# A change to a kernel

A Trainium2 kernel in Tile for eight cores. Each change is traced through the code before it is run; then its result is given, and at the end why.

## The inputs

From the reference program:

~~~python
D_MODEL = 1024
BATCH = 1
SEQ = 256
DEPTH = 2
GRID_W = 64
N_META = 16
HEAD_DIM = 64
N_Q_HEADS = D_MODEL // HEAD_DIM
N_KV_HEADS = 4
GROUP = N_Q_HEADS // N_KV_HEADS
QKV_WIDTH = (N_Q_HEADS + 2 * N_KV_HEADS) * HEAD_DIM
Q_BLOCK = 128
ROPE_AXIS = HEAD_DIM // 2
ROPE_THETA = 10000.0
D_RNN = D_MODEL
N_RG_BLOCKS = 4
RG_BW = D_RNN // N_RG_BLOCKS
CONV_W = 4
CONV_LEFT = 2
RG_C = 8.0
D_FF = 2816
N_ATTN = (DEPTH + 1) // 2
N_REC = DEPTH // 2
NORM_EPS = 1e-6
kernel_name = "hybrid_gqa_rglru_macaron_encoder"
_drawn_inputs = setup_float32
def setup_float32(seed: int = 0) -> dict:
    key = jax.random.key(0)
    ks = jax.random.split(key, 20)
    nrm = lambda k, shape, fan_in: jax.random.normal(k, shape, jnp.float32) * (fan_in ** -0.5)
    a0 = jax.random.uniform(ks[14], (N_REC, 2, D_RNN), jnp.float32, 0.9, 0.999)
    return {
        "x": jax.random.normal(ks[0], (BATCH, SEQ, D_MODEL), jnp.float32),
        "meta_tokens": jax.random.normal(ks[1], (N_META, D_MODEL), jnp.float32),
        "norm_gains": 1.0 + 0.05 * jax.random.normal(ks[2], (DEPTH, 6, D_MODEL), jnp.float32),
        "ffn_w_in": nrm(ks[3], (DEPTH, 2, D_MODEL, 2 * D_FF), D_MODEL),
        "ffn_w_out": nrm(ks[4], (DEPTH, 2, D_FF, D_MODEL), D_FF),
        "attn_w_qkv": nrm(ks[5], (N_ATTN, D_MODEL, QKV_WIDTH), D_MODEL),
        "attn_q_gain": 1.0 + 0.05 * jax.random.normal(ks[6], (N_ATTN, HEAD_DIM), jnp.float32),
        "attn_k_gain": 1.0 + 0.05 * jax.random.normal(ks[7], (N_ATTN, HEAD_DIM), jnp.float32),
        "attn_w_o": nrm(ks[8], (N_ATTN, N_Q_HEADS * HEAD_DIM, D_MODEL), N_Q_HEADS * HEAD_DIM),
        "rec_w_in": nrm(ks[9], (N_REC, D_MODEL, 2 * D_RNN), D_MODEL),
        "rec_conv_w": nrm(ks[10], (N_REC, CONV_W, D_RNN), CONV_W),
        "rec_conv_b": 0.01 * jax.random.normal(ks[11], (N_REC, D_RNN), jnp.float32),
        "rec_gate_w": nrm(ks[12], (N_REC, 2, 2, N_RG_BLOCKS, RG_BW, RG_BW), RG_BW),
        "rec_gate_b": 0.01 * jax.random.normal(ks[13], (N_REC, 2, 2, D_RNN), jnp.float32),
        "rec_lambda": jnp.log(a0) - jnp.log1p(-a0),
        "rec_w_out": nrm(ks[15], (N_REC, D_RNN, D_MODEL), D_RNN),
    }
def setup_float32(seed=0):
    import zlib
    import numpy as np
    out = dict(_drawn_inputs(seed))
    spreads = {}
    factors = {'rec_conv_b': 4.296, 'rec_gate_b': 34.252}
    for name, (base, spread) in spreads.items():
        noise = np.random.default_rng([zlib.crc32(name.encode()), seed]).standard_normal(out[name].shape)
        drawn = base * np.exp(spread * noise) if base else spread * noise
        out[name] = __import__('jax').numpy.asarray(drawn.astype(out[name].dtype))
    for name, factor in factors.items():
        out[name] = (out[name] * factor).astype(out[name].dtype)
    return out
def setup_inputs():
    return {k: jnp.asarray(v).astype(jnp.bfloat16) for k, v in setup_float32(0).items()}
~~~

## The kernel

This version passes the check below.

~~~python
import ml_dtypes
import numpy as np
import concourse.bass as bass
from concourse import mybir
AF = mybir.ActivationFunctionType
ALU = mybir.AluOpType
BF = mybir.dt.bfloat16
F32 = mybir.dt.float32
W = [12, 11, 11]
NC = len(W)
T = [8 * w for w in W]
OFF = [sum(T[:i]) for i in range(NC)]
L = 272
EPS = 1e-6
MT = [0, 128, 224]
def input_shard_spec():
    every = ("core_a", "core_b", "hbm")
    return {
        "ffn_w_out": (None, None, every, None),
        "attn_w_o": (None, every, None),
        "rec_w_out": (None, every, None),
        "rec_gate_w": (None, None, None, ("core_a", "core_b"), None, "hbm"),
    }
def _tables():
    inv = 1.0 / (10000.0 ** (np.arange(0, 32, 2, dtype=np.float32) / 32.0))
    n = np.arange(256)
    row = np.concatenate([np.zeros(16), n // 64]).astype(np.float32)
    col = np.concatenate([np.zeros(16), n % 64]).astype(np.float32)
    theta = np.concatenate([row[:, None] * inv, col[:, None] * inv], axis=-1).astype(np.float32)
    cos = np.tile(np.cos(theta).T, (4, 1)).astype(np.float32)
    sin = np.tile(np.sin(theta).T, (4, 1)).astype(np.float32)
    mats = np.zeros((128, 9, 128), np.float32)
    mats[:, 0] = np.eye(128)
    mats[:, 1] = 1.0 / 1024
    mats[:, 2] = 1.0
    rot = np.zeros((64, 64), np.float32)
    for i in range(32):
        rot[i + 32, i] = -1.0
        rot[i, i + 32] = 1.0
    blk = np.full((64, 64), 1.0 / 64)
    for h in range(2):
        s = slice(64 * h, 64 * h + 64)
        mats[s, 3, s] = blk
        mats[s, 4, s] = rot
        mats[0:64, 5, s] = blk
        mats[0:64, 6, s] = np.eye(64)
        mats[0:64, 7, s] = rot
    return np.stack([cos, sin], 1), mats.reshape(128, -1).astype(ml_dtypes.bfloat16)
def kernel(tc, ins, outs):
    nc = tc.nc
    out = outs[0]
    cs_np, mats_np = _tables()
    cs_dr = nc.inline_tensor(np.ascontiguousarray(cs_np.reshape(128, -1)), name="rope_tab")
    mats_dr = nc.inline_tensor(mats_np, name="mats_tab")
    pid = nc.sync.partition_id()
    with (
        tc.sbuf_pool(name="per", bufs=1) as per,
        tc.sbuf_pool(name="wk", bufs=1) as wk,
        tc.psum_pool(name="ps", bufs=2) as pp,
        tc.tile_pool(name="dr", bufs=1, space=bass.MemoryType.DRAM) as drp,
    ):
        def psum(tag, dt=F32):
            return pp.tile([128, 512 if dt == F32 else 1024], dt, tag=tag, name=tag, bufs=2 if tag in ("o", "s", "ga") else 1)
        dma = nc.sync.dma_start
        mats = per.tile([128, 9, 128], BF, name="mats")
        rows = per.tile([96, 128], BF, name="rows")
        rows2 = per.tile([18, 128], BF, name="rows2")
        XT = [per.tile([T[c], 1024], BF, name=f"xt{c}") for c in range(NC)]
        x, meta = ins["x"], ins["meta_tokens"]
        mats3 = mats_dr[:, :].rearrange("p (a b) -> p a b", a=9)
        adma = nc.scalar.dma_start
        adma(out=XT[0][16:T[0], :], in_=x[0, 0:T[0] - 16, :])
        adma(out=XT[0][0:16, :], in_=meta[:, :])
        adma(out=mats[:, 0:2, :], in_=mats3[:, 0:2, :])
        dma(out=rows[:], in_=ins["norm_gains"][:, :, :].rearrange("l i (f d) -> (l i f) d", d=128))
        WI, WO = {}, {}
        feed = []
        DEP = mybir.DependencyInfo(mybir.DependencyClass.Sync, mybir.DependencyReason.DATA)
        def tick(ins, n=1):
            for _ in range(n):
                if feed:
                    ds = feed.pop(0)()
                    for d in ds if isinstance(ds, list) else [ds]:
                        tc.add_manual_dep(d.ins, ins.ins.name, DEP)
        def add_wi(l, f, n=2, first=False):
            t = per.tile([128, 8, 2, 352], BF, name=f"wi{l}{f}")
            src = ins["ffn_w_in"][l, f].rearrange("(k p) n -> p k n", p=128)
            for gu in range(2):
                for k in range(0, 8, n):
                    feed.append(lambda k=k, gu=gu: dma(out=t[:, k:k + n, gu, :], in_=src[:, k:k + n, bass.ds(pid * 352 + gu * 2816, 352)]))
            WI[l, f] = t
        def add_wo(l, f):
            t = per.tile([128, 3, 1024], BF, name=f"wo{l}{f}")
            src = ins["ffn_w_out"][l, f]
            for k in range(2):
                feed.append(lambda k=k: dma(out=t[:, k, :], in_=src[128 * k:128 * k + 128, :]))
            nc.gpsimd.memset(t[0:32, 2, :], 0.0)
            feed.append(lambda: dma(out=t[32:128, 2, :], in_=src[256:352, :]))
            WO[l, f] = t
        nc.scalar.preload_act_table_set("natural_log_exp_and_others")
        def load_x(c):
            feed.append(lambda: dma(out=XT[c][:], in_=x[0, OFF[c] - 16:OFF[c] - 16 + T[c], :]))
        add_wi(0, 0)
        load_x(1)
        feed.insert(4, feed.pop())
        add_wo(0, 0)
        load_x(2)
        feed.insert(11, feed.pop())
        for d in feed:
            d()
        feed.clear()
        sel = [per.tile([128, w], BF, name=f"sel{w}") for w in (12, 11)]
        for t in sel:
            w = t.shape[1]
            dma(out=t[:], in_=mats_dr[:, bass.ds(pid * w, w)])
        SEL = [sel[0], sel[1], sel[1]]
        own = pid * 128
        half = pid % 2
        oth = ((pid // 2) * 2 + (1 - half)) * 128
        kvh = (pid // 2) * 64
        cw, cb = ins["rec_conv_w"], ins["rec_conv_b"]
        dma(out=rows2[16:17, :].rearrange("a (b c) -> a b c", b=2), in_=ins["attn_q_gain"][:, :].unsqueeze(1).to_broadcast([1, 2, 64]))
        dma(out=rows2[17:18, :].rearrange("a (b c) -> a b c", b=2), in_=ins["attn_k_gain"][:, :].unsqueeze(1).to_broadcast([1, 2, 64]))
        dma(out=rows2[0:4, :], in_=cw[0, :, bass.ds(own, 128)])
        dma(out=rows2[4:5, :], in_=cb[:, bass.ds(own, 128)])
        dma(out=rows2[5:7, :], in_=ins["rec_lambda"][0, :, bass.ds(own, 128)])
        dma(out=rows2[7:11, :], in_=ins["rec_gate_b"][0, :, :, bass.ds(own, 128)].rearrange("a b c -> (a b) c"))
        dma(out=rows2[11:15, :], in_=cw[0, :, bass.ds(oth, 128)])
        dma(out=rows2[15:16, :], in_=cb[:, bass.ds(oth, 128)])
        def F(out, in_):
            feed.append(lambda: dma(out=out, in_=in_))
        F(mats[:, 2:9, :], mats3[:, 2:9, :])
        wqkv = per.tile([128, 8, 256], BF, name="wqkv")
        qsrc = ins["attn_w_qkv"][0].rearrange("(k p) n -> p k n", p=128)
        for k in range(0, 8, 4):
            F(wqkv[:, k:k + 4, 0:128], qsrc[:, k:k + 4, bass.ds(own, 128)])
        F(wqkv[:, :, 128:192], qsrc[:, :, bass.ds(kvh + 1024, 64)])
        F(wqkv[:, :, 192:256], qsrc[:, :, bass.ds(kvh + 1280, 64)])
        cs = per.tile([128, 2, L], F32, name="cs")
        F(cs[:], cs_dr[:, :].rearrange("p (a b) -> p a b", a=2))
        w_o = per.tile([128, 1024], BF, name="w_o")
        F(w_o[:], ins["attn_w_o"][0])
        add_wi(0, 1)
        add_wo(0, 1)
        add_wi(1, 0)
        add_wo(1, 0)
        wr = per.tile([128, 8, 384], BF, name="wr")
        rsrc = ins["rec_w_in"][0].rearrange("(k p) n -> p k n", p=128)
        for i, o in enumerate((own, own + 1024, oth + 1024)):
            for k in range(0, 8, 4):
                F(wr[:, k:k + 4, 128 * i:128 * i + 128], rsrc[:, k:k + 4, bass.ds(o, 128)])
        wg = per.tile([128, 2, 4, 128], BF, name="wg")
        gsrc = ins["rec_gate_w"][0, :, :, 0].rearrange("a b i j -> i (a b) j")
        F(wg[:, 0], gsrc[bass.ds(half * 128, 128)])
        F(wg[:, 1], gsrc[bass.ds((1 - half) * 128, 128)])
        wro = per.tile([128, 1024], BF, name="wro")
        F(wro[:], ins["rec_w_out"][0])
        add_wi(1, 1)
        add_wo(1, 1)
        ident = mats[:, 0, :]
        mean1 = mats[:, 1, :]
        ones = mats[:, 2, :]
        eps = per.tile([128, 1], F32, name="eps")
        nc.vector.memset(eps[:], EPS)
        one = per.tile([128, 1], F32, name="one")
        nc.vector.memset(one[:], 1.0)
        tiny = per.tile([128, 1], F32, name="tiny")
        nc.vector.memset(tiny[:], 1e-18)
        G = per.tile([128, 96], F32, name="G")
        G2 = per.tile([128, 18], F32, name="G2")
        GP = per.tile([128, 96], F32, name="GP")
        QZ = per.tile([128, 2, L], BF, name="QZ")
        KD = per.tile([128, L], BF, name="KD")
        nc.gpsimd.memset(QZ[:], 0.0)
        V = per.tile([128, NC, 2, 128], BF, name="V")
        nc.gpsimd.memset(V[:], 1.0)
        WT = per.tile([128, 512], BF, name="WT")
        nc.vector.memset(WT[:], 0.0)
        def warm(n, tag="o"):
            p = psum(tag)
            for _ in range(n):
                nc.tensor.matmul(p[:], WT[:, 0:128], WT[:], start=True, stop=True)
        def gain(i, c, n=None):
            return G[:, 8 * i:8 * i + 8].unsqueeze(2).to_broadcast([128, 8, W[c]])
        def gpost(i, c):
            return GP[:, 8 * i:8 * i + 8].unsqueeze(2).to_broadcast([128, 8, W[c]])
        XN = [per.tile([128, 8, 8, W[c]], BF, name=f"xn{c}") for c in range(NC)]
        SEND = [per.tile([128, 8, 8, W[c]], BF, name=f"send{c}") for c in range(NC)]
        RECV = [per.tile([128, 8, 8, W[c]], BF, name=f"recv{c}") for c in range(NC)]
        FIN = [drp.tile([8, W[c], 1024], BF, name=f"fin{c}") for c in range(NC)]
        HR = [per.tile([128, 8, W[c]], F32, name=f"hr{c}") for c in range(NC)]
        def rsqrt(o, i, scale=1.0, n=128):
            ln = wk.tile(list(o.shape), F32, tag=f"ln{o.shape[-1]}_{len(o.shape)}", name="ln")
            nc.scalar.activation(ln[:], i, AF.Ln, bias=eps[:n], scale=scale)
            return nc.scalar.activation(o, ln[:], AF.Exp, scale=-0.5)
        X0 = [per.tile([128, 8, T[c]], BF, name=f"x0{c}") for c in range(NC)]
        def gains():
            pt = psum("o", BF)
            nc.tensor.transpose(pt[:, 0:96], rows[:], ident[0:96, 0:96])
            nc.vector.tensor_copy(G[:], pt[:, 0:96])
        def half_gains():
            nc.vector.tensor_copy(GP[:], G[:, 0:96])
            for l in range(2):
                for i in (1, 5):
                    s = slice(8 * (6 * l + i), 8 * (6 * l + i) + 8)
                    nc.vector.tensor_scalar_mul(GP[:, s], GP[:, s], 0.5)
        DGX = [per.tile([128, 128], BF, name=f"dgx{c}") for c in range(NC)]
        SS, PN = {}, {}
        def first_stats(c):
            n = T[c]
            junk = wk.tile([128, 1024], BF, tag="junk", name="junk")
            ss = wk.tile([128, 2], F32, tag=f"ss{c}", name="ss")
            rr = wk.tile([128, 1], F32, tag=f"rr{c}", name="rr")
            nc.scalar.activation(junk[:n, 0:512], XT[c][:, 0:512], AF.Square, accum_out=ss[:n, 0:1])
            nc.vector.tensor_tensor_reduce(junk[:n, 512:1024], XT[c][:, 512:1024], XT[c][:, 512:1024], 1.0 / 1024, EPS,
                                           ALU.mult, ALU.add, accum_out=ss[:n, 1:2])
            if c == 0:
                gains()
            SS[c] = ss, rr
        def first_rstd(c):
            n = T[c]
            ss, rr = SS[c]
            nc.scalar.activation(rr[:n], ss[:n, 0:1], AF.Ln, bias=ss[:n, 1:2], scale=1.0 / 1024)
            nc.scalar.activation(rr[:n], rr[:n], AF.Exp, scale=-0.5)
            nc.vector.tensor_scalar_mul(DGX[c][:n, :n], ident[0:n, 0:n], rr[:n])
        def first_norm(c):
            n = T[c]
            PN[c] = []
            for h in range(2):
                pt = psum("s")
                for f in range(4):
                    g = 4 * h + f
                    nc.tensor.matmul(pt[:, f * n:(f + 1) * n], XT[c][:, 128 * g:128 * g + 128], DGX[c][:n, :n], start=True, stop=True)
                PN[c].append(pt)
        def first_gain(c):
            n = T[c]
            for h, pt in enumerate(PN.pop(c)):
                nc.vector.tensor_tensor(X0[c][:, 4 * h:4 * h + 4, :], pt[:, 0:4 * n].rearrange("p (f t) -> p f t", f=4),
                                        G[:, 4 * h:4 * h + 4].unsqueeze(2).to_broadcast([128, 4, n]), ALU.mult)
        def residual(c):
            pt = psum("s")
            pw = 16
            for f in range(8):
                nc.tensor.matmul(pt[:, pw * f:pw * f + W[c]], XT[c][:, 128 * f:128 * f + 128], SEL[c][0:T[c], :], start=True, stop=True)
            nc.vector.tensor_copy(HR[c][:], pt[:, 0:8 * pw].rearrange("p (f w) -> p f w", f=8)[:, :, 0:W[c]])
        nsem = NC * 13
        with tc.collective(
            replica_groups=[list(range(8))],
            shared_outs=[t[:] for t in XN + RECV + FIN],
            sems=nsem,
        ) as cc:
            sems = list(cc.sems)
            def send_out(c):
                s = sems.pop()
                inc = cc.remote_dma_broadcast_einops(
                    RECV[c][:].rearrange("p r f w -> p r (f w)"),
                    SEND[c][:].rearrange("p r f w -> p r (f w)"),
                    remote_sem=s, rearrange="R p S f -> S p R f")
                cc.wait_inc(s, inc, acquire=[RECV[c][:]])
            def gather(c, src):
                s = sems.pop()
                inc = cc.remote_dma_broadcast_einops(
                    XN[c][:].rearrange("p r f w -> p r (f w)"),
                    src[:].rearrange("p f w -> p (f w)"),
                    remote_sem=s, repeat="R p f -> S p R f")
                cc.wait_inc(s, inc, acquire=[XN[c][:]])
            def evict(c, po, f0, nf, eng):
                dst = SEND[c][:, :, f0:f0 + nf, :].rearrange("p r f w -> p f r w")
                src = po[:, 0:nf * T[c]].rearrange("p (f r w) -> p f r w", f=nf, r=8)
                if eng == 0:
                    nc.scalar.copy(dst, src)
                else:
                    nc.vector.tensor_copy(dst, src)
            def params():
                pt = psum("o", BF)
                nc.tensor.transpose(pt[:, 0:18], rows2[:], ident[0:18, 0:18])
                nc.vector.tensor_copy(G2[:], pt[:, 0:18])
                nc.vector.memset(G2[64:128, 17:18], 1.0)
            class Item:
                pass
            def out_piece(it, g):
                c = it.c
                n = T[c]
                po = psum("o")
                for f, k in [(f, k) for ks in ((0, 1), (2,)) for f in range(4) for k in ks if k < len(it.rhs)]:
                        mm = nc.tensor.matmul(po[:, f * n:(f + 1) * n], it.lhs(k, 4 * g + f), it.rhs[k],
                                              start=(f == 0 and k == 0), stop=(f == 3 and k == len(it.rhs) - 1))
                evict(c, po, 4 * g, 4, getattr(it, "ev", (0, 1))[g])
                if g == 1:
                    send_out(c)
            def red_piece(it):
                c = it.c
                w, n = W[c], T[c]
                pm = psum(getattr(it, "rtag", "s"))
                m = pm[:, 0:n]
                for r in range(8):
                    nc.tensor.matmul(m, ident, RECV[c][:, r].rearrange("p f w -> p (f w)"), start=(r == 0), stop=(r == 7))
                m3 = m.rearrange("p (f w) -> p f w", f=8)
                it.sq = wk.tile([128, 8, w], BF, tag=f"sq{c}", name="sq")
                nc.scalar.activation(it.sq[:], m3, AF.Square)
                it.gm = wk.tile([128, 8, w], F32, tag=f"gm{c}", name="gm")
                nc.vector.tensor_tensor(it.gm[:], m3, gpost(it.ipost, c), ALU.mult)
            def t1_piece(it):
                c = it.c
                w = W[c]
                p1 = psum("s")
                for f in range(8):
                    nc.tensor.matmul(p1[:, 0:w], mean1, it.sq[:, f, :], start=(f == 0), stop=(f == 7))
                r1 = wk.tile([128, w], F32, tag=f"r1{c}", name="r1")
                rsqrt(r1[:], p1[:, 0:w])
                t = wk.tile([128, 8, w], F32, tag=f"t{c}", name="t")
                nc.vector.tensor_tensor(t[:], it.gm[:], r1[:].unsqueeze(1).to_broadcast([128, 8, w]), ALU.mult)
                it.xs = wk.tile([128, 8, w], BF, tag=f"xs{c}", name="xs")
                if it.inext is None:
                    it.xs = wk.tile([128, w, 8], BF, tag=f"xf{c}", name="xf")
                    nc.vector.tensor_tensor(it.xs[:].rearrange("p w f -> p f w"), HR[c][:], t[:], ALU.add)
                    return
                nc.vector.tensor_tensor(HR[c][:], HR[c][:], t[:], ALU.add)
            def t1b_piece(it):
                c = it.c
                w = W[c]
                if it.inext is None:
                    return
                it.sq2 = wk.tile([128, 8, w], BF, tag=f"sq2{c}", name="sq2")
                nc.scalar.activation(it.sq2[:], HR[c][:], AF.Square)
                it.hg = wk.tile([128, 8, w], F32, tag=f"hg{c}", name="hg")
                nc.vector.tensor_tensor(it.hg[:], HR[c][:], gain(it.inext, c), ALU.mult)
            def t2_piece(it):
                c = it.c
                w = W[c]
                if it.inext is None:
                    finish(c, it.xs)
                    return
                p2 = psum("s")
                for f in range(8):
                    nc.tensor.matmul(p2[:, 0:w], mean1, it.sq2[:, f, :], start=(f == 0), stop=(f == 7))
                r2 = wk.tile([128, w], F32, tag=f"r2{c}", name="r2")
                rsqrt(r2[:], p2[:, 0:w])
                nc.vector.tensor_tensor(it.xs[:], it.hg[:], r2[:].unsqueeze(1).to_broadcast([128, 8, w]), ALU.mult)
                gather(c, it.xs)
            def do(it, piece):
                k = piece[0]
                if k == "W":
                    warm(int(piece[1:]))
                elif k == "O":
                    out_piece(it, int(piece[1]))
                elif k == "R":
                    red_piece(it)
                elif k == "N":
                    first_norm(int(piece[1]))
                elif k == "n":
                    first_gain(int(piece[1]))
                elif k == "q":
                    first_rstd(int(piece[1]))
                elif k == "H":
                    residual(int(piece[1]))
                elif k == "Q":
                    first_stats(int(piece[1]))
                elif piece == "Ta":
                    t1_piece(it)
                elif piece == "Tb":
                    t1b_piece(it)
                elif piece == "T2":
                    t2_piece(it)
                else:
                    it.main(piece)
            def ffn_item(l, f, c, ipost, inext):
                it = Item()
                it.c, it.ipost, it.inext = c, ipost, inext
                n = T[c]
                wi, wo = WI[l, f], WO[l, f]
                xin = (lambda k: X0[c][:, k, :]) if (l, f) == (0, 0) else (lambda k: XN[c][:, :, k, :])
                act = wk.tile([128, 3 * n], BF, tag=f"act{c}", name="act")
                if c == 2 and f == 0:
                    it.ev = (0, 0)
                it.lhs = lambda k, fb: wo[:, k, 128 * fb:128 * fb + 128]
                it.rhs = [act[:, k * n:(k + 1) * n] for k in range(3)]
                it.ps = {}
                def main(piece):
                    gu, m = piece[0], int(piece[1])
                    if m == 0 or piece == "G2":
                        p = psum({"G0": "ga", "G2": "gb", "U0": "u"}[piece])
                        it.ps[gu] = it.ps.get(gu, []) + [p]
                    p = it.ps[gu][-1]
                    q = 0 if piece == "G2" else m
                    for k in range(8):
                        mm = nc.tensor.matmul(p[:, q * n:(q + 1) * n], wi[:, k, "GU".index(gu), MT[m]:MT[m] + 128], xin(k),
                                              start=(k == 0), stop=(k == 7))
                    if piece == "U0" and (l, f, c) != (0, 0, 0):
                        tick(mm, 4)
                    A, B = slice(0, 2 * n), slice(2 * n, 3 * n)
                    if piece == "G0":
                        it.sg = wk.tile([128, 3 * n], F32, tag=f"sg{c}", name="sg")
                        it.s2 = wk.tile([128, 3 * n], F32, tag=f"s2{c}", name="s2")
                    sg, s2 = it.sg, it.s2
                    if piece == "G1":
                        nc.scalar.activation(sg[:, A], p[:, 0:2 * n], AF.Exp, scale=-1.0)
                    elif piece == "G2":
                        nc.scalar.activation(sg[:, B], p[:, 0:n], AF.Exp, scale=-1.0)
                    elif piece == "U0":
                        for h, q, m in ((A, it.ps["G"][0], 2 * n), (B, it.ps["G"][1], n)):
                            nc.scalar.activation(sg[:, h], sg[:, h], AF.Ln, bias=one[:])
                            nc.scalar.activation(sg[:, h], sg[:, h], AF.Exp, scale=-1.0)
                            nc.vector.tensor_tensor(s2[:, h], sg[:, h], q[:, 0:m], ALU.mult)
                    elif piece == "U2":
                        nc.vector.tensor_tensor(act[:, A], s2[:, A], p[:, 0:2 * n], ALU.mult)
                        nc.vector.tensor_tensor(act[:, B], s2[:, B], p[:, B], ALU.mult)
                it.main = main
                return it
            def attn_in_item(c):
                it = Item()
                it.c = c
                n, o = T[c], OFF[c]
                def main(piece):
                    if piece == "I0":
                        it.pq = psum("ga")
                        it.sq = wk.tile([128, 2 * n], BF, tag=f"asq{c}", name="asq")
                        it.qk = wk.tile([128, 2, n], BF, tag=f"aqk{c}", name="aqk")
                        for m in range(2):
                            for k in range(8):
                                mm = nc.tensor.matmul(it.pq[:, m * n:(m + 1) * n], wqkv[:, k, 128 * m:128 * m + 128], XN[c][:, :, k, :],
                                                      start=(k == 0), stop=(k == 7))
                        tick(mm, 2)
                    qk, sq = it.qk, it.sq
                    if piece == "P1":
                        nc.scalar.activation(qk[:, 1], it.pq[:, n:2 * n], AF.Copy, scale=G2[:, 17:18])
                        nc.scalar.activation(qk[:, 0], it.pq[:, 0:n], AF.Copy, scale=G2[:, 16:17])
                        nc.scalar.activation(sq[:], it.pq[:, 0:2 * n], AF.Square)
                    elif piece == "p1":
                        it.pr = pr = psum(("u", "gb")[c % 2])
                        nc.tensor.matmul(pr[:, n:2 * n], mats[:, 6, :], qk[:, 1], start=True, stop=True)
                        nc.tensor.matmul(pr[:, 3 * n:4 * n], mats[:, 7, :], qk[:, 1], start=True, stop=True)
                        nc.tensor.matmul(pr[:, 0:n], ident, qk[:, 0], start=True, stop=True)
                        nc.tensor.matmul(pr[:, 2 * n:3 * n], mats[:, 4, :], qk[:, 0], start=True, stop=True)
                        po = psum("o")
                        it.pss = pss = po[:, 0:2 * n]
                        it.pv = pv = po[:, 256:320].bitcast(BF)
                        nc.tensor.matmul(pss[:, 0:n], mats[:, 3, :], sq[:, 0:n], start=True, stop=True)
                        nc.tensor.matmul(pss[:, n:2 * n], mats[:, 5, :], sq[:, n:2 * n], start=True, stop=True)
                        nc.tensor.transpose(pv[0:n, 0:128], qk[:, 1], ident)
                    elif piece == "P2":
                        it.rr = rr = wk.tile([128, 2 * n], F32, tag=f"arr{c}", name="arr")
                        rsqrt(rr[:], it.pss)
                        it.a = a = wk.tile([128, 2, n], F32, tag=f"aa{c}", name="aa")
                        b = wk.tile([128, 2, n], F32, tag=f"ab{c}", name="ab")
                        cosb = cs[:, 0, o:o + n].unsqueeze(1).to_broadcast([128, 2, n])
                        sinb = cs[:, 1, o:o + n].unsqueeze(1).to_broadcast([128, 2, n])
                        pr4 = it.pr[:, 0:4 * n].rearrange("p (a b n) -> p a b n", a=2, b=2)
                        nc.vector.tensor_tensor(a[:], pr4[:, 0], cosb, ALU.mult)
                        nc.vector.tensor_tensor(b[:], pr4[:, 1], sinb, ALU.mult)
                        nc.vector.tensor_tensor(a[:], a[:], b[:], ALU.add)
                    elif piece == "P3":
                        a, rr, pv = it.a, it.rr, it.pv
                        nc.vector.tensor_tensor(KD[:, o:o + n], a[:, 1], rr[:, n:2 * n], ALU.mult)
                        for h in range(2):
                            s = slice(64 * h, 64 * h + 64)
                            nc.vector.tensor_tensor(QZ[s, h, o:o + n], a[s, 0], rr[s, 0:n], ALU.mult)
                        for h in range(2):
                            nc.scalar.copy(V[0:n, c, h, 64 * h:64 * h + 64], pv[0:n, 64:128])
                        it.pv = it.pss = it.pr = it.pq = None
                it.main = main
                return it
            def core_item(c):
                it = Item()
                it.c, it.ipost, it.inext = c, 3, 4
                n, o = T[c], OFF[c]
                ob = wk.tile([128, n], BF, tag=f"ob{c}", name="ob")
                it.lhs = lambda k, fb: w_o[:, 128 * fb:128 * fb + 128]
                it.rhs = [ob[:]]
                it.dg, it.e, it.mx = [], [], []
                def main(piece):
                    h = int(piece[1])
                    if piece[0] == "S":
                        pS = psum("g" + "ab"[h])
                        mm = nc.tensor.matmul(pS[0:n, 0:L], QZ[:, h, o:o + n], KD[:], start=True, stop=True)
                        tick(mm)
                        mx = wk.tile([128, 1], F32, tag=f"mx{h}{c}", name="mx")
                        nc.vector.reduce_max(mx[0:n], pS[0:n, 0:L], axis=mybir.AxisListType.X)
                        it.mx.append(mx)
                    elif piece[0] == "D":
                        mx = it.mx[h]
                        dg = wk.tile([128, 128], BF, tag=f"dg{h}{c}", name="dg")
                        nc.vector.tensor_scalar(dg[0:n, 0:n], ident[0:n, 0:n], mx[0:n], -1.0, ALU.mult, ALU.mult)
                        it.dg.append(dg)
                    elif piece[0] == "E":
                        pT = psum("uo"[h])
                        e = wk.tile([128, NC, n], BF, tag=f"pt{h}{c}", name="pt")
                        for kc in range(NC):
                            nk, ok = T[kc], OFF[kc]
                            d = pT[0:nk, kc * n:(kc + 1) * n]
                            nc.tensor.matmul(d, KD[:, ok:ok + nk], QZ[:, h, o:o + n], start=True, stop=False)
                            mm = nc.tensor.matmul(d, ones[0:n, 0:nk], it.dg[h][0:n, 0:n], start=False, stop=True)
                        nc.scalar.activation(e[0:T[0], 0, :], pT[0:T[0], 0:n], AF.Exp, scale=0.125)
                        nc.scalar.activation(e[0:T[1], 1:3, :], pT[0:T[1], n:3 * n].rearrange("p (a n) -> p a n", a=2), AF.Exp, scale=0.125)
                        it.e.append(e)
                    else:
                        po = psum("s")
                        for h in range(2):
                            for kc in range(NC):
                                nk = T[kc]
                                mm = nc.tensor.matmul(po[:, h * n:(h + 1) * n], V[0:nk, kc, h, :], it.e[h][0:nk, kc, :], start=(kc == 0), stop=(kc == NC - 1))
                        rc = wk.tile([128, n], F32, tag=f"orc{c}", name="orc")
                        for h in range(2):
                            a, b = slice(64 * h, 64 * h + 64), slice(64 - 64 * h, 128 - 64 * h)
                            nc.scalar.activation(rc[a], po[b, h * n:(h + 1) * n], AF.Ln)
                        nc.scalar.activation(rc[:], rc[:], AF.Exp, scale=-1.0)
                        for h in range(2):
                            a = slice(64 * h, 64 * h + 64)
                            nc.vector.tensor_tensor(ob[a], rc[a], po[a, h * n:(h + 1) * n], ALU.mult)
                it.main = main
                return it
            DG = per.tile([128, 8, 128], BF, name="DG")
            c4 = per.tile([128, 2], F32, name="c4")
            nc4 = per.tile([128, 2], F32, name="nc4")
            nc8 = per.tile([128, 2], F32, name="nc8")
            hb = per.tile([128, 4], F32, name="hb")
            la = per.tile([128, 2], F32, name="la")
            XR = per.tile([128, 2, L + 3], BF, name="XR")
            XC = per.tile([128, 2, L], BF, name="XC")
            GE = per.tile([128, L], F32, name="GE")
            TG = per.tile([128, 4, L], F32, name="TG")
            TA = per.tile([128, 2, L], F32, name="TA")
            AA = per.tile([128, 2, L], F32, name="AA")
            BB = per.tile([128, 2, L], F32, name="BB")
            SQ = per.tile([128, 2, L], F32, name="SQ")
            HS = per.tile([128, 2, L], F32, name="HS")
            Y = per.tile([128, L], BF, name="Y")
            def rec_lam():
                lam = G2[:, 5:7]
                nc.scalar.activation(la[:], lam, AF.Abs)
                nc.scalar.activation(la[:], la[:], AF.Exp, scale=-1.0)
                nc.scalar.activation(la[:], la[:], AF.Ln, bias=one[:])
                nc.scalar.activation(c4[:], lam, AF.Relu, scale=-1.0)
            def rec_setup(c):
                if c == 0:
                    for j in range(4):
                        nc.vector.tensor_scalar_mul(DG[:, j, :], ident, G2[:, j:j + 1])
                elif c == 1:
                    for j in range(4):
                        nc.vector.tensor_scalar_mul(DG[:, 4 + j, :], ident, G2[:, 11 + j:12 + j])
                else:
                    nc.vector.tensor_tensor(c4[:], c4[:], la[:], ALU.add)
                    nc.vector.tensor_scalar_mul(c4[:], c4[:], 4.0)
                    nc.vector.tensor_scalar_mul(nc4[:], c4[:], -1.0)
                    nc.vector.tensor_scalar_mul(nc8[:], c4[:], -2.0)
                    nc.vector.tensor_scalar_mul(hb[:], G2[:, 7:11], 0.5)
                    nc.gpsimd.memset(XR[:, :, 0:2], 0.0)
                    nc.gpsimd.memset(XR[:, :, L + 2:L + 3], 0.0)
            GR = per.tile([128, L], F32, name="GR")
            def rec_in_item(c):
                it = Item()
                it.c = c
                n, o = T[c], OFF[c]
                def main(piece):
                    i = int(piece[1])
                    if i == 0:
                        it.p = psum("ga")
                    elif i == 2:
                        it.p = psum("s")
                    m = (1, 2, 0)[i]
                    for k in range(8):
                        mm = nc.tensor.matmul(it.p[:, m * n:(m + 1) * n], wr[:, k, 128 * m:128 * m + 128], XN[c][:, :, k, :],
                                              start=(k == 0), stop=(k == 7))
                    tick(mm)
                    if m == 2:
                        nc.vector.tensor_copy(XR[:, :, 2 + o:2 + o + n], it.p[:, n:3 * n].rearrange("p (a n) -> p a n", a=2))
                    elif m == 0:
                        nc.vector.tensor_copy(GR[:, o:o + n], it.p[:, 0:n])
                it.main = main
                return it
            rng = [(0, T[0] + T[1] - 1), (T[0] + T[1] - 1, L)]
            GT = per.tile([128, L], F32, name="GT")
            def rec_conv(c):
                a, b = rng[c]
                n = b - a
                p = psum(("u", "gb")[c])
                for i in range(2):
                    for j in range(4):
                        nc.tensor.matmul(p[:, i * n:(i + 1) * n], DG[:, 4 * i + j, :], XR[:, i, a + j:b + j], start=(j == 0), stop=(j == 3))
                for i in range(2):
                    nc.vector.tensor_scalar_add(XC[:, i, a:b], p[:, i * n:(i + 1) * n], G2[:, (4, 15)[i]:(5, 16)[i]])
            def rec_gate(c):
                a, b = rng[c]
                n = b - a
                qs = [psum("o"), psum("o")]
                for g in (0, 2, 1, 3):
                    for i in range(2):
                        nc.tensor.matmul(qs[g % 2][:, (g // 2) * n:(g // 2 + 1) * n], wg[:, i, g, :], XC[:, i, a:b], start=(i == 0), stop=(i == 1))
                for g in (0, 2, 1, 3):
                    nc.scalar.activation(TG[:, g, a:b], qs[g % 2][:, (g // 2) * n:(g // 2 + 1) * n], AF.Tanh, scale=0.5, bias=hb[:, g:g + 1])
            def rec_s(c):
                a, b = rng[c]
                for d in range(2):
                    nc.vector.tensor_scalar(AA[:, d, a:b], TG[:, 2 * d, a:b], c4[:, d:d + 1], c4[:, d:d + 1], ALU.mult, ALU.add)
            def rec_tau():
                nc.scalar.activation(TA[:], AA[:], AF.Tanh)
                nc.scalar.activation(SQ[:], AA[:], AF.Exp, scale=-2.0)
                nc.vector.scalar_tensor_tensor(SQ[:], SQ[:], 1.0, TA[:], ALU.add, ALU.mult)
            def rec_gelu1(a, b):
                nc.vector.tensor_tensor(GT[:, a:b], GR[:, a:b], GR[:, a:b], ALU.mult)
                nc.vector.tensor_scalar(GT[:, a:b], GT[:, a:b], 0.044715, 1.0, ALU.mult, ALU.add)
                nc.vector.tensor_tensor(GT[:, a:b], GT[:, a:b], GR[:, a:b], ALU.mult)
            def rec_gelu2():
                nc.scalar.activation(GT[:], GT[:], AF.Tanh, scale=0.7978845608028654)
            def rec_gelu3():
                nc.vector.scalar_tensor_tensor(GE[:], GT[:], 1.0, GR[:], ALU.add, ALU.mult)
            def rec_u(c):
                a, b = rng[c]
                for d in range(2):
                    nc.vector.scalar_tensor_tensor(BB[:, d, a:b], TG[:, 2 * d + 1, a:b], 1.0, XC[:, 0, a:b], ALU.add, ALU.mult)
            def rec_ab():
                for d in range(2):
                    nc.scalar.activation(SQ[:, d], SQ[:, d], AF.Sqrt)
                nc.scalar.preload_act_table_set("natural_log_exp_and_others")
                nc.vector.tensor_tensor(BB[:, 0, :], BB[:, 0, :], SQ[:, 0, :], ALU.mult)
                nc.vector.tensor_tensor_scan(HS[:, 0, :], AA[:, 0, :], BB[:, 0, :], 0.0, ALU.mult, ALU.add)
                nc.gpsimd.tensor_tensor(BB[:, 1, :], BB[:, 1, :], SQ[:, 1, :], ALU.mult)
            def rec_item(c):
                it = Item()
                it.c, it.ipost, it.inext = c, 9, 10
                it.ev = (0, 0) if c else (0, 1)
                it.lhs = lambda k, fb: wro[:, 128 * fb:128 * fb + 128]
                a, b = OFF[c], OFF[c] + T[c]
                it.rhs = [Y[:, a:b]]
                def main(piece):
                    rv = lambda t: t[:, 1, a:b][:, ::-1]
                    nc.vector.tensor_tensor_scan(rv(HS), rv(AA), rv(BB),
                                                 0.0 if c == NC - 1 else HS[:, 1, b:b + 1], ALU.mult, ALU.add)
                    hs = wk.tile([128, T[c]], F32, tag=f"hs{c}", name="hs")
                    nc.vector.tensor_tensor(hs[:], HS[:, 0, a:b], HS[:, 1, a:b], ALU.add)
                    nc.vector.scalar_tensor_tensor(Y[:, a:b], hs[:], 0.25, GE[:, a:b], ALU.mult, ALU.mult)
                it.main = main
                return it
            late = []
            def finish(c, xs):
                w = W[c]
                ot = wk.tile([8 * w, 128], BF, tag=f"ot{c}", name="ot")
                pt = psum("gb", BF)
                nc.tensor.transpose(pt[0:8 * w, 0:128], xs[:].rearrange("p w f -> p (w f)"), ident)
                done = nc.scalar.copy(ot[:], pt[0:8 * w, 0:128])
                s = sems.pop()
                inc = cc.remote_dma_broadcast_einops(FIN[c][:].rearrange("r w (f d) -> r (w f) d", f=8), ot[:], remote_sem=s, repeat="R p f -> S R p f")
                cc.wait_inc(s, inc, acquire=[FIN[c][:]])
                lo = 16 if c == 0 else 0
                def store():
                    return dma(out=out[0, OFF[c] - 16 + lo:OFF[c] - 16 + T[c], :], in_=FIN[c][:].rearrange("r w d -> (r w) d")[lo:T[c], :])
                if c == 1:
                    late.append(store)
                    return
                for st in late:
                    if c == 0:
                        tc.add_manual_dep(st().ins, done.ins.name, DEP)
                store()
            C = list(range(NC))
            hist = []
            def slot(it, pat):
                hist.append(it)
                for tok in pat.split():
                    d = tok.count("'")
                    do(hist[-1 - d], tok.rstrip("'"))
            FF = "G0 Ta'' O0' O1' Tb'' G1 T2'' G2 U0 U1 U2 R'"
            F1 = "Ta'' Tb'' G0 G1 R' T2'' G2 Ta' Tb' U0 U1 U2 T2'"
            F2 = "G0 O0' O1' G1 G2 U0 U1 U2 R'"
            E = mybir.EngineType
            with tc.manual_schedule(engines={E.PE, E.Activation, E.DVE, E.SP}):
                warm(6)
                first_stats(0)
                first_rstd(0)
                warm(2)
                first_norm(0)
                first_gain(0)
                warm(2)
                first_stats(1)
                first_rstd(1)
                slot(ffn_item(0, 0, 0, 1, 2), "G0 G1 G2 N1 n1 U0 U1 U2")
                hist[-1].ev = (0, 0)
                slot(ffn_item(0, 0, 1, 1, 2), "Q2 G0 G1 G2 q2 O0' O1' U0 N2 U1 U2 n2 H0 H1 H2")
                half_gains()
                slot(ffn_item(0, 0, 2, 1, 2), "G0 R'' G1 Ta'' O0' O1' Tb'' G2 T2'' U0 U1 U2 R'")
                params()
                who = {"f": hist[-2], "g": hist[-1]}
                who.update({str(c): attn_in_item(c) for c in C})
                for tok in ("gO0 fTa gO1 fTb 0I0 fT2 0P1 0p1 0P2 gR 0P3 1I0 gTa 1P1 1W2 gTb gT2 1p1 1P2 1P3 1W7 "
                            "2I0 2P1 2p1 2W1 2P2 2P3 2W1").split():
                    do(who[tok[0]], tok[1:])
                    if tok == "1P3":
                        rec_lam()
                cores = [core_item(c) for c in C]
                cores[0].rtag = "ga"
                hist += cores
                for tok in ("0S0 0S1 0D0 0D1 1S0 0E0 1S1 0E1 1D0 1D1 2S0 1E0 2S1 2D0 2D1 0V0 1E1 0W2 0O0 0O1 2E0 1V0 2E1 0W3 1O0 1O1 "
                            "2V0 0R 0Ta 2O0 2O1 0Tb 1R 0T2 0W1 1Ta 0W1 2R 1Tb 0W4").split():
                    do(cores[int(tok[0])], tok[1:])
                slot(ffn_item(0, 1, 0, 5, 6), "G0 T2'' G1 Ta' G2 U0 Tb' U1 U2 T2'")
                slot(ffn_item(0, 1, 1, 5, 6), F2)
                slot(ffn_item(0, 1, 2, 5, 6), FF)
                for c in C:
                    slot(ffn_item(1, 0, c, 7, 8), FF)
                    rec_setup(c)
                slot(rec_in_item(0), "O0' Ta'' O1' Tb'' I0 I1 T2'' I2 W3 R' Ta' Tb'")
                slot(rec_in_item(1), "I0 W4 T2'' I1 I2")
                nc.scalar.preload_act_table_set("exp_and_others")
                rec_conv(0)
                slot(rec_in_item(2), "I0 I1")
                rec_gate(0)
                rec_conv(1)
                rec_s(0)
                rec_gate(1)
                rec_s(1)
                slot(hist.pop(), "I2")
                warm(24)
                rec_gelu1(0, L)
                rec_tau()
                for d in range(2):
                    nc.scalar.activation(AA[:, d], AA[:, d], AF.Exp, scale=-1.0)
                rec_gelu2()
                nc.scalar.preload_act_table_set("sqrt_and_others")
                rec_u(0)
                rec_u(1)
                rec_gelu3()
                rec_ab()
                recs = [rec_item(c) for c in C]
                hist += recs[::-1]
                for tok in ("2Y0 2O0 2O1 0W1 1Y0 1O0 1O1 0W1 0Y0 0O0 0O1 2R 0W1 2Ta 0W1 1R 2Tb 0W1 0R 2T2 1Ta 0W1 1Tb 0W1").split():
                    do(recs[int(tok[0])], tok[1:])
                slot(ffn_item(1, 1, 2, 11, None), "G0 T2'' G1 Ta' G2 U0 Tb' U1 U2 T2'")
                slot(ffn_item(1, 1, 1, 11, None), F2)
                slot(ffn_item(1, 1, 0, 11, None), "G0 O0' Ta'' O1' G1 G2 U0 U1 U2 T2''")
                slot(None, "O0' O1' R'' W1 Ta'' W1 R' T2'' Ta' W2 T2'")
~~~

## The check

Each version is built for the chip and then run in the instruction-level simulator with its race detector on. The run must end, and the outputs must be finite and agree with the reference within bounds. A version can fail by a data race, a semaphore race, a deadlock, NaN or inf, wrong values, a read of memory that it has not written, or a refusal by the build. The simulator fills memory that was never written with NaN and refuses most reads of bytes that still belong to an earlier tile. Tile gives a tile its slot at its first write; tiles of one tag take their slots in the order in which the code first writes them, while other ready work may be reordered; a deadlock over slots is found when the kernel is built.

## Change 1, to the kernel above

~~~diff
--- before.py
+++ after.py
@@ -674,14 +674,14 @@
                 first_rstd(1)
                 slot(ffn_item(0, 0, 0, 1, 2), "G0 G1 G2 N1 n1 U0 U1 U2")
                 hist[-1].ev = (0, 0)
-                slot(ffn_item(0, 0, 1, 1, 2), "Q2 G0 G1 G2 q2 O0' O1' U0 N2 U1 U2 n2 H0 H1 H2")
+                slot(ffn_item(0, 0, 1, 1, 2), "Q2 G0 G1 q2 G2 O0' O1' N2 n2 U0 U1 U2 W2 H0")
                 half_gains()
-                slot(ffn_item(0, 0, 2, 1, 2), "G0 R'' G1 Ta'' O0' O1' Tb'' G2 T2'' U0 U1 U2 R'")
+                slot(ffn_item(0, 0, 2, 1, 2), "W1 G0 R'' G1 Ta'' O0' O1' H1 Tb'' G2 T2'' H2 U0 U1 U2 R'")
                 params()
                 who = {"f": hist[-2], "g": hist[-1]}
                 who.update({str(c): attn_in_item(c) for c in C})
                 for tok in ("gO0 fTa gO1 fTb 0I0 fT2 0P1 0p1 0P2 gR 0P3 1I0 gTa 1P1 1W2 gTb gT2 1p1 1P2 1P3 1W7 "
-                            "2I0 2P1 2p1 2W1 2P2 2P3 2W1").split():
+                            "2I0 2P1 2p1 2W1 2P2 2P3 2W3").split():
                     do(who[tok[0]], tok[1:])
                     if tok == "1P3":
                         rec_lam()
~~~

### Trace

1. Hunk by hunk.
 - Slot of item (0,0,1): `q2` moves before `G2`; `N2 n2` move before `U0`; `H1 H2` leave; `W2` is added before `H0`. This touches PSUM tags "s", "o", "gb" and "u", and `DGX[2]`, `X0[2]`, `HR[0]`.
 - Slot of item (0,0,2): `W1` is added in front, `H1` after `O1'`, `H2` after `T2''`. This touches tags "o" and "s", and `HR[1]`, `HR[2]`.
 - Attention list: the last `2W1` becomes `2W3`, on tag "o".

2. Do the tokens parse? `do` takes `W` as `warm(int(piece[1:]))`, and `H`, `N`, `n`, `q` as `int(piece[1])`. `hist[-1 - d]` is unaffected, since only `slot` appends. In the third slot `hist` holds items 0, 1, 2, so `R''` is item 0 and `O0'` is item 1. Afterwards `who` takes f = item 1 and g = item 2 as before. Parsing closes.

3. Does the earlier `q2` read finished statistics? `first_stats(2)` runs at `Q2`, first in the slot: ScalarE writes `ss[:n, 0:1]`, VectorE writes `ss[:n, 1:2]`, and `SS[c] = ss, rr` is set. `q2` then does Ln and Exp on ScalarE and writes `DGX[2]` on VectorE. Tile inserts the cross-engine waits. `G2`'s Exp into `sg[:, B]` now follows on ScalarE and shares nothing with `rr`. `G1`'s Exp on `sg[:, A]` comes earlier. Closed.

4. Do `N2` and `n2` have their operands? `N2` multiplies `XT[2]` (84+... rows: T = [96, 88, 88], so n = 88) by `DGX[2][:88, :88]`, written at `q2`. Each "s" tile gets 4·88 = 352 columns, under 512. `n2` pops `PN[2]`, set by `N2`, and reads `pt[:, 0:352]`, all written. `G` was filled by `gains()` in `first_stats(0)`. `X0[2]` is first read by `G0` of item 2, later. The "84+..." above is a slip: n is simply 88.

5. Can the "s" ring of two banks lock? Order of first writes from here: N2a, N2b, H0, R(item 0), Ta(item 0), H1, T2(item 0), H2, R(item 1).
 - N2a and N2b replace the two N1 tiles, read by `n1` in the prior slot.
 - H0 takes N2a's bank, which needs `n2` on VectorE, traced just after `N2`.
 - R takes N2b's bank; Ta takes H0's, freed by the `HR[0]` copy.
 - H1 takes R's, freed by the Square and the `it.gm` multiply, both traced inside `R''`.
 - T2 takes Ta's, freed by the Ln in `rsqrt`; H2 takes H1's, freed by its copy; R(item 1) takes T2's.
 Each wait points to an instruction earlier in the written order, and the manual schedule keeps that order on PE, ScalarE, VectorE and SP. No cycle appears, and a wait on a bank's release also rules out two engines in one bank.

6. Is `HR` written before each use? `t1_piece` does `HR[c] + t`, so `H` must precede `Ta`.
 - c = 0: `H0` ends slot 2; `Ta''` is in slot 3.
 - c = 1: `H1` sits in slot 3; item 1's `Ta` is `fTa` in the later list.
 - c = 2: `H2` sits in slot 3; item 2's `Ta` is `gTa`, later.
 A late `H1` would have overwritten an updated `HR[1]`, but no update of `HR[1]` precedes it. `XT` and `SEL` are single tiles in `per`, so their bytes remain. The copy reads only `[:, :, 0:W[c]]`, exactly the columns the matmuls write at pitch 16.

7. `has_written`: each residual matmul has `start=True, stop=True` on its own columns, and nothing accumulates afterwards in that tile. The Trainium skill's PSUM page says `first_mm` clears bits and not data, so the eight column groups survive one another.

8. Tag "o": `O0'`, `O1'` of item 0, then `W2`'s tile, `W1`'s tile, then `O0'`, `O1'` of item 1, then `params`. The evictions of item 0 are traced before `W2`. A warm tile has no reader and frees when its matmuls end. `WT` is memset at setup. `2W3` follows `2P3`, where `rr` and `pv` have their last readers, and issues three matmuls instead of one in one tile. Its space is the same.

9. Is gain order kept? `half_gains()` still sits between the slots; the first `gpost` read is `R''`. VectorE merely has `H1` and `H2` copies after it now, on other tiles.

10. Exchanges and feed: the order send(0), send(1), gather(0), send(2) is unchanged, so `sems.pop()` gives each exchange the same semaphore as before. `U0` still pops 4 feed entries on its last matmul, in the same sequence, with the DMA waiting on the matmul. `mats[:, 2:9]` is loaded before any attention use.

11. Weighing: no fault was met. The riskiest new access is `H1` placed among item 0's reductions, writing `HR[1]` and taking an "s" bank. It closes because `fTa` follows it and the bank's previous readers sit in `R''`, before it. The forecast is a pass.

Verdict before the run: it passes the check (chance of passing: 95 in 100).

### Result

The version passed the check.

## Why change 1 passed

A near version read memory that it had not written, or went out of bounds:

~~~text
concourse.bass_interp.WorkerFailure: Worker process crashed during simulation: 1 (exit code 1), 2 (exit code 1), 3 (exit code 1), 4 (exit code 1), 5 (exit code 1), 6 (exit code 1), 7 (exit code 1), 8 (exit code 1)
Worker 1 raised RuntimeError: Attempt to read data for sbuf tensor hr0_189 (id: 47) accessed memory that's uninitialized
(The other workers' errors are in this exception's `raised`, and on stderr.)
~~~

From that version to this one:

~~~diff
--- before.py
+++ after.py
@@ -675,12 +675,12 @@
                 slot(ffn_item(0, 0, 0, 1, 2), "G0 G1 G2 N1 n1 U0 U1 U2")
                 hist[-1].ev = (0, 0)
-                slot(ffn_item(0, 0, 1, 1, 2), "Q2 G0 G1 q2 G2 O0' O1' N2 n2 U0 U1 U2 W2")
+                slot(ffn_item(0, 0, 1, 1, 2), "Q2 G0 G1 q2 G2 O0' O1' N2 n2 U0 U1 U2 W2 H0")
                 half_gains()
-                slot(ffn_item(0, 0, 2, 1, 2), "G0 W1 R'' G1 Ta'' O0' O1' Tb'' G2 H0 H1 T2'' H2 U0 U1 U2 R'")
+                slot(ffn_item(0, 0, 2, 1, 2), "W1 G0 R'' G1 Ta'' O0' O1' H1 Tb'' G2 T2'' H2 U0 U1 U2 R'")
                 params()
                 who = {"f": hist[-2], "g": hist[-1]}
                 who.update({str(c): attn_in_item(c) for c in C})
                 for tok in ("gO0 fTa gO1 fTb 0I0 fT2 0P1 0p1 0P2 gR 0P3 1I0 gTa 1P1 1W2 gTb gT2 1p1 1P2 1P3 1W7 "
-                            "2I0 2P1 2p1 2W1 2P2 2P3 2W1").split():
+                            "2I0 2P1 2p1 2W1 2P2 2P3 2W3").split():
                     do(who[tok[0]], tok[1:])
                     if tok == "1P3":
~~~

The change could most easily have broken in the order of `residual` and `t1_piece`. `H0` makes the first write to `HR[0]`, through `nc.vector.tensor_copy(HR[c][:], ...)`. Item 0's `Ta''` then reads and updates it through `nc.vector.tensor_tensor(HR[c][:], HR[c][:], t[:], ALU.add)`. In this version `H0` ends the second slot and `Ta''` stands in the third, so the write is traced before the read and becomes its dependency.

The near version left `H0` out of the second slot and wrote `R'' G1 Ta'' ... G2 H0 H1`. There `Ta''` reads `HR[0]` with no earlier writer. The message names tensor `hr0_189` as uninitialized, which fits that read. It names no instruction, but before `H0` that version reads `HR[0]` only in `Ta''` and after it in `Tb''`, so the `Ta''` read comes first.

`H1` and `H2` may stay in the third slot, because items 1 and 2 reach `Ta` only in the later list, as `fTa` and `gTa`. That holds in both versions.

The deciding rule fits the code and the message: dependencies follow the order in which accesses are traced, so a read traced before any write of its tile has no such write to wait for and finds bytes that this tile has not written.

On a chip. No chip run of this version is shown, and a pass in the simulator leaves that open.

The trace in hindsight. Step 6 decided it: it states that "`H` must precede `Ta`" and closes c = 0 with "`H0` ends slot 2; `Ta''` is in slot 3", which is the point where the near version failed. No step's conclusion proves false here, but two remarks say too much. Step 2's "only `slot` appends" passes over `hist += cores` and `hist += recs[::-1]`, which stand after the changed slots and leave their indices alone. Step 5's "also rules out two engines in one bank" holds only between successive tiles of a bank: within one tile of `red_piece`, ScalarE's Square and VectorE's `it.gm` multiply both read the bank, and a release does not part them. The row count "84+..." in step 4 is withdrawn there; n is 88. Step 5's ring order recounts correctly: N2a, N2b, H0, R, Ta, H1, T2, H2, R(item 1) over two banks. It rests in part on how the manual schedule orders engines, which the printed code does not show. The pass settles, for the simulator, the doubts over the "s" and "o" rings.

To carry over. When a piece that first writes a persistent tile is moved within a hand-written order, find the first piece that reads or updates that tile, for each chunk separately, and check that the write is still traced before it.
